# Conditioned block with state-space, convolution and attention branches and routed experts

A Trainium2 kernel in Tile, and a series of changes to it. Each change is traced through the code, then its result is given.

The kernel normalizes and modulates the input, runs state-space, convolution and attention branches, projects their joined outputs, and then routes tokens to 16 experts. Many float32 products, those of the experts among them, are formed on TensorE from high and low F32R parts: for the experts, ScalarE writes the high part, and VectorE or GpSimd subtracts to get the low part. In the expert section the sync queue loads raw weight blocks, `ahead` splits them into `weh` and `wel` tiles some pieces before they are used, and each expert uses 12 pieces. Tokens are gathered from `h2d` by indirect DMA, transposed and multiplied, and the weighted result is added into `out` by an accumulating indirect DMA. This section runs under `tc.manual_schedule()`, while the framework generates the semaphores and hands out the tile slots.

## The inputs

The reference program's inputs, by name, type and shape:

~~~text
x: float32 [1, 1024, 1024]
c: float32 [1, 1024]
ada_w: float32 [1, 1024, 6144]
ada_b: float32 [1, 6144]
norm1_g: float32 [1, 1024]
w_in: float32 [1, 1024, 2568]
forget_b: float32 [1, 8]
lam_re: float32 [1, 16, 64]
lam_im: float32 [1, 16, 64]
log_dt: float32 [1, 16]
ssm_b_re: float32 [1, 16, 64, 16]
ssm_b_im: float32 [1, 16, 64, 16]
ssm_c_re: float32 [1, 16, 16, 64]
ssm_c_im: float32 [1, 16, 16, 64]
ssm_d: float32 [1, 256]
glu_w: float32 [1, 256, 256]
glu_b: float32 [1, 256]
q_norm_g: float32 [1, 64]
k_norm_g: float32 [1, 64]
conv_w: float32 [1, 3, 256]
out_norm_g: float32 [1, 1024]
w_out: float32 [1, 1024, 1024]
norm2_g: float32 [1, 1024]
w_router: float32 [1024, 16]
router_bias: float32 [16]
w_gate: float32 [1, 16, 1024, 512]
w_up: float32 [1, 16, 1024, 512]
w_down: float32 [1, 16, 512, 1024]
~~~

## The kernel

This version passes the check below. Parts that the changes do not touch are left out, as marked.

~~~python
import math
from contextlib import ExitStack
import concourse.bass as bass
import concourse.tile as tile
from concourse import mybir
from concourse._compat import with_exitstack
F32 = mybir.dt.float32
F32R = mybir.dt.float32r
BF16 = mybir.dt.bfloat16
I32 = mybir.dt.int32
AF = mybir.ActivationFunctionType
ALU = mybir.AluOpType
AX = mybir.AxisListType
PSUM = bass.MemoryType.PSUM
DRAM = bass.MemoryType.DRAM
P = 128
S = 1024
D = 1024
NT = S // P
KD = D // P
EPS = 1e-6
NH = 8
HD = 64
NE = 16
DE = 512
MAGIC = 12582912.0
RAW = 5
def ap_of(t, off, dims):
    return bass.AP(tensor=t.tensor, offset=t.offset + off, ap=[list(d) for d in dims])
def block_kernel(tc, I, out, dbg=None, upto="all"):
    nc = tc.nc
    V, A, G, T = nc.vector, nc.scalar, nc.gpsimd, nc.tensor
    dump = dbg if dbg is not None else (lambda name, ap: None)
    stack = ExitStack()
    with stack:
        _emit(tc, nc, V, A, G, T, I, out, dump, upto, stack)
def _emit(tc, nc, V, A, G, T, I, out, dump, upto, stack):
    enter = stack.enter_context
    cp = enter(tc.tile_pool(name="cp", bufs=1, side="left"))
    dp = enter(tc.tile_pool(name="dp", bufs=1, space=DRAM))
    def new_stack():
        es = ExitStack()
        stack.callback(es.close)
        return es
    def tt(o, a, b, op, eng=None):
        (eng or V).tensor_tensor(o, a, b, op=op)
    def rsqrt(pool, a, tag):
        shp = list(a.shape)
        i = pool.tile(shp, I32, name=tag + "_i", tag=tag + "_i")
        y = pool.tile(shp, F32, name=tag + "_y", tag=tag + "_y")
        t = pool.tile(shp, F32, name=tag + "_t", tag=tag + "_t")
        V.tensor_scalar(i, a.bitcast(I32), 1, None, op0=ALU.logical_shift_right)
        V.tensor_scalar(y[:].bitcast(I32), i, -1.0, float(0x5F3759DF), op0=ALU.mult, op1=ALU.add)
        for _ in range(3):
            V.scalar_tensor_tensor(t, y, -0.5, y, op0=ALU.mult, op1=ALU.mult)
            V.tensor_tensor(t, t, a, op=ALU.mult)
            V.scalar_tensor_tensor(y, t, 1.5, y, op0=ALU.add, op1=ALU.mult)
        return y
    def rms_scale(pool, ss, n, tag):
        m = pool.tile(list(ss.shape), F32, name=tag + "_m", tag=tag + "_m")
        V.tensor_scalar(m, ss, 1.0 / n, EPS, op0=ALU.mult, op1=ALU.add)
        return rsqrt(pool, m[:], tag)
    identF = cp.tile([P, P], F32, name="identF")
# ... lines 64 to 66 left out
    identR = cp.tile([P, P], F32R, name="identR")
    V.tensor_copy(identR, identF)
    identB = cp.tile([P, P], BF16, name="identB")
    V.tensor_copy(identB, identF)
    onesF = cp.tile([P, P], F32, name="onesF")
    V.memset(onesF, 1.0)
    triF = cp.tile([P, P], F32, name="triF")
    G.affine_select(out=triF, in_=onesF, compare_op=ALU.is_ge, fill=0.0, base=0,
                    pattern=[[1, P]], channel_multiplier=-1)
    triS = cp.tile([P, P], F32, name="triS")
    tt(triS, triF, identF, ALU.subtract)
    maskF = cp.tile([P, P], F32, name="maskF")
# ... lines 79 to 81 left out
    maskB = cp.tile([P, P], BF16, name="maskB")
    V.tensor_copy(maskB, maskF)
    blkF = cp.tile([P, P], F32, name="blkF")
# ... lines 85 to 87 left out
    NPV = 48 + 8 + 8 + 8 + 6
    pv = cp.tile([P, NPV], F32, name="pv")
    prow = cp.tile([P, P], F32, name="prow")
# ... lines 91 to 97 left out
    c_act = cp.tile([P, 8], F32, name="c_act")
    c_in = cp.tile([P, 8], F32, name="c_in")
    nc.sync.dma_start(out=c_in, in_=I["c"].rearrange("o (p t) -> (o p) t", t=8))
    A.activation(c_act, c_in, AF.Silu)
    s1T = cp.tile([P, 8], F32, name="s1T")
    b1T = cp.tile([P, 8], F32, name="b1T")
    adaw = I["ada_w"].rearrange("(p t) n -> p t n", t=8)
    es_ps1 = new_stack()
    ps_mm = es_ps1.enter_context(tc.tile_pool(name="ps_mm", bufs=3, space=PSUM))
    ps_tp = es_ps1.enter_context(tc.tile_pool(name="ps_tp", bufs=3, space=PSUM))
    ps_ms = es_ps1.enter_context(tc.tile_pool(name="ps_ms", bufs=2, space=PSUM))
    es_h = new_stack()
    hp = es_h.enter_context(tc.tile_pool(name="hp", bufs=1, side="left"))
    hTh = hp.tile([P, KD, S], F32R, name="hTh")
    hTl = hp.tile([P, KD, S], F32R, name="hTl")
    with ExitStack() as es0:
        xp = es0.enter_context(tc.tile_pool(name="xp", bufs=4, side="left"))
        ap = es0.enter_context(tc.tile_pool(name="ap", bufs=6, side="left"))
        ac = es0.enter_context(tc.tile_pool(name="ac", bufs=1, side="left"))
        tp0 = es0.enter_context(tc.tile_pool(name="tp0", bufs=3, side="left"))
        pvp = ps_ms.tile([P, P], F32, name="pvp", tag="ms")
# ... lines 119 to 121 left out
        for half in (1, 0):
            acc = ac.tile([P, 1024], F32, name=f"acc{half}")
            accs[half] = acc
            for t in range(8):
                w = ap.tile([P, 1024], F32, name="adw", tag="adw")
                nc.sync.dma_start(out=w, in_=adaw[:, t, half * 1024:(half + 1) * 1024])
                if t == 0:
                    V.tensor_scalar(acc, w, c_act[:, 0:1], None, op0=ALU.mult)
                else:
                    V.scalar_tensor_tensor(acc, w, c_act[:, t:t + 1], acc, op0=ALU.mult, op1=ALU.add)
        sump = ps_ms.tile([P, 16], F32, name="sump", tag="ms")
# ... lines 133 to 142 left out
        for i in range(NT):
            xt = xp.tile([P, D], F32, name="xt", tag="xt")
            nc.gpsimd.dma_start(out=xt, in_=I["x"][i * P:(i + 1) * P, :])
            sq = tp0.tile([P, D], F32, name="sq", tag="sq", bufs=1)
            ss = tp0.tile([P, 1], F32, name="ss", tag="ss")
# ... lines 148 to 151 left out
            if i % 4 == 3:
                half = i // 4
                for k in range(KD):
                    pt = ps_tp.tile([P, 512], F32, name="pt", tag="tp")
                    for j in range(4):
                        T.transpose(pt[:, j * P:(j + 1) * P], xn_t[half * 4 + j][:, k * P:(k + 1) * P], identF)
                    h32 = tp0.tile([P, 512], F32, name="h32", tag="h32")
# ... lines 159 to 167 left out
    def load_split(pool, src, n, tag, kn=KD, raw_k=2, raw_bufs=3, bufs=2, scale=None):
        hi = pool.tile([P, kn, n], F32R, name=tag + "h", tag=tag + "h", bufs=bufs)
        lo = pool.tile([P, kn, n], F32R, name=tag + "l", tag=tag + "l", bufs=bufs)
        parts = src if isinstance(src, list) else [src]
        for k0 in range(0, kn, raw_k):
            raw = pool.tile([P, raw_k, n], F32, name=tag + "r", tag=tag + "r", bufs=raw_bufs)
# ... lines 174 to 178 left out
            for k in range(raw_k):
                kk = k0 + k
                if scale is None:
                    A.activation(hi[:, kk, :], raw[:, k, :], AF.Copy)
                    tt(lo[:, kk, :], raw[:, k, :], hi[:, kk, :].bitcast(F32), ALU.subtract)
                else:
                    A.activation(hi[:, kk, :], raw[:, k, :], AF.Copy, scale=scale[:, kk:kk + 1])
                    V.scalar_tensor_tensor(lo[:, kk, :], raw[:, k, :], scale[:, kk:kk + 1],
                                           hi[:, kk, :].bitcast(F32), op0=ALU.mult, op1=ALU.subtract)
        return hi, lo
    def mm3(o, sh, sl, mh, ml, kn=KD):
        for k in range(kn):
            T.matmul(o, lhsT=sh(k), rhs=mh(k), start=(k == 0), stop=False)
            T.matmul(o, lhsT=sl(k), rhs=mh(k), start=False, stop=False)
        for k in range(kn):
            T.matmul(o, lhsT=sh(k), rhs=ml(k), start=False, stop=(k == kn - 1))
    es_s5 = new_stack()
    s5 = es_s5.enter_context(tc.tile_pool(name="s5", bufs=1, side="right"))
    sm = es_s5.enter_context(tc.tile_pool(name="sm", bufs=1, side="right"))
    cnt = [0]
    def small(shape=(P, 8), dt=F32):
        cnt[0] += 1
        return sm.tile(list(shape), dt, name=f"sm{cnt[0]}")
    def ld8(nm):
        t = small()
        nc.gpsimd.dma_start(out=t, in_=ap_of(I[nm], 0, [[1, P], [P, 8]]))
        return t
# ... lines 206 to 210 left out
    def mul(a, b, shape=(P, 8)):
        o = small(shape)
        tt(o, a, b, ALU.mult)
        return o
    def rnd(x, scale):
        o = small()
        V.tensor_scalar(o, x, scale, MAGIC, op0=ALU.mult, op1=ALU.add)
        V.tensor_scalar(o, o, MAGIC, None, op0=ALU.subtract)
        return o
# ... lines 220 to 283 left out
    def cmul(o_re, o_im, ar, ai, br, bi, t1, t2, eng=None):
        tt(t1, ar, br, ALU.mult, eng)
        tt(t2, ai, bi, ALU.mult, eng)
        tt(o_re, t1, t2, ALU.subtract, eng)
        tt(t1, ar, bi, ALU.mult, eng)
        tt(t2, ai, br, ALU.mult, eng)
        tt(o_im, t1, t2, ALU.add, eng)
# ... lines 291 to 305 left out
    br_, bi_ = s5.tile([P, 8, 16], F32, name="br_"), s5.tile([P, 8, 16], F32, name="bi_")
    for t_, nm in ((br_, "ssm_b_re"), (bi_, "ssm_b_im")):
        nc.gpsimd.dma_start(out=t_, in_=ap_of(I[nm], 0, [[16, P], [2048, 8], [1, 16]]))
    bbr, bbi = s5.tile([P, 8, 16], F32, name="bbr"), s5.tile([P, 8, 16], F32, name="bbi")
# ... lines 310 to 313 left out
    ct = s5.tile([P, 2, P], F32, name="ct")
    cl = s5.tile([P, 2, P], F32, name="cl")
# ... lines 316 to 319 left out
    pc = ps_ms.tile([P, 2, P], F32, name="pc", tag="ms")
# ... lines 321 to 327 left out
    car = s5.tile([P, 8, 9, 16], F32, name="car")
    can = s5.tile([P, 8, 9, 16], F32, name="can")
    ta = s5.tile([P, 8, 9, 16], F32, name="ta", tag="ta")
    tb = s5.tile([P, 8, 9, 16], F32, name="tb", tag="tb")
# ... lines 332 to 338 left out
    wbt = s5.tile([P, 2, 8, 8, 16], F32, name="wbt", tag="wv")
# ... lines 340 to 349 left out
    wb = s5.tile([P, 2, 8, P], F32, name="wb", tag="wx")
    for n in range(2):
        for r4 in range(2):
            pt = ps_tp.tile([P, 512], F32, name="pt", tag="tp")
# ... lines 354 to 357 left out
    gk = s5.tile([16, 16, 8, 16], F32, name="gk", tag="uy")
    gkv = gk[:].rearrange("p (r t) d h -> p t r (d h)", t=2)
    for two in range(2):
        sl = slice(64 * two, 64 * two + 64)
        for r4 in range(2):
            pg = ps_ms.tile([16, 4, P], F32, name="pg", tag="ms")
# ... lines 364 to 370 left out
    dsk = s5.tile([16, 16], F32, name="dsk")
    nc.gpsimd.dma_start(out=dsk, in_=ap_of(I["ssm_d"], 0, [[1, 16], [16, 16]]))
    dsd = s5.tile([16, 16, 16], F32, name="dsd")
    tt(dsd, dsk[:, :, None].to_broadcast([16, 16, 16]), identF[:16, None, :16].to_broadcast([16, 16, 16]), ALU.mult)
    tt(gk[:, :, 0, :], gk[:, :, 0, :], dsd, ALU.add)
    kt = s5.tile([P, 16, P], F32, name="kt")
# ... lines 377 to 389 left out
    tr = s5.tile([P, 8, P], F32, name="tr")
    ti = s5.tile([P, 8, P], F32, name="ti")
    dec = s5.tile([P, 8, P], F32, name="dec")
    t1 = s5.tile([P, 8, P], F32, name="t1", tag="ta")
    t2 = s5.tile([P, 8, P], F32, name="t2", tag="tb")
# ... lines 395 to 409 left out
    wp = es_w.enter_context(tc.tile_pool(name="wp", bufs=2, side="left"))
# ... lines 411 to 413 left out
    u_tok = s5.tile([P, 16, 8, 16], F32, name="u_tok", tag="uy")
    f_sb = s5.tile([P, NH, 8], F32, name="f_sb")
    for j in range(8):
        pm = ps_mm.tile([P, 512], F32, name="pm", tag="mm")
# ... lines 418 to 422 left out
    fb = s5.tile([P, NH], F32, name="fb")
    nc.gpsimd.dma_start(out=fb, in_=ap_of(I["forget_b"], 0, [[0, P], [1, NH]]))
    cumd = dp.tile([NH, S], F32, name="cumd")
    with tc.tile_pool(name="fp", bufs=1, side="left") as fp:
        fl = fp.tile([P, NH, 8], F32, name="fl")
        tt(fl, f_sb, fb[:, :, None].to_broadcast([P, NH, 8]), ALU.add)
        na = fp.tile([P, NH, 8], F32, name="na")
        V.scalar_tensor_tensor(na, fl, -1.0, fl, op0=ALU.mult, op1=ALU.min)
        ex = fp.tile([P, NH, 8], F32, name="ex")
        A.activation(ex, na, AF.Exp)
        dn = fp.tile([P, NH, 8], F32, name="dn")
        V.tensor_scalar(dn, ex, 2.0, None, op0=ALU.add)
        V.reciprocal(dn, dn)
        sv = fp.tile([P, NH, 8], F32, name="sv")
        tt(sv, ex, dn, ALU.mult)
        s2 = fp.tile([P, NH, 8], F32, name="s2")
        tt(s2, sv, sv, ALU.mult)
        q = fp.tile([P, NH, 8], F32, name="q")
# ... lines 441 to 446 left out
        lf = fp.tile([P, NH, 8], F32, name="lf")
        V.scalar_tensor_tensor(lf, q, -2.0, fl, op0=ALU.mult, op1=ALU.add)
        d0 = fp.tile([P, NH, 8], F32, name="d0")
        V.memset(d0, 1.0)
        V.memset(d0[:, :, 0:1], 0.0)
        cu = fp.tile([P, NH, 8], F32, name="cu")
        V.tensor_tensor_scan(cu[:].rearrange("p h j -> p (h j)"), d0[:].rearrange("p h j -> p (h j)"),
                             lf[:].rearrange("p h j -> p (h j)"), 0.0, op0=ALU.mult, op1=ALU.add)
        tot = fp.tile([P, NH], F32, name="tot")
        V.tensor_copy(tot, cu[:, :, 7])
        po = ps_ms.tile([P, NH], F32, name="po", tag="ms")
        T.matmul(po, lhsT=triS, rhs=tot, start=True, stop=True)
        offs = fp.tile([P, NH], F32, name="offs")
        V.tensor_copy(offs, po)
        nq = fp.tile([P, NH, 8], F32, name="nq")
# ... lines 462 to 465 left out
    ug = s5.tile([P, 16, P], F32, name="ug")
    for r4 in range(4):
        pt = ps_tp.tile([P, 512], F32, name="pt", tag="tp")
# ... lines 469 to 471 left out
    vv = s5.tile([P, 2, 8, P], F32, name="vv", tag="wv")
    vr, vi = vv[:, 0], vv[:, 1]
    for r2 in range(4):
        px = ps_ms.tile([P, 2, 2, P], F32, name="px", tag="ms")
# ... lines 476 to 484 left out
    xx = s5.tile([P, 2, 8, P], F32, name="xx", tag="wx")
# ... lines 486 to 497 left out
    ys = s5.tile([P, 8, 256], F32, name="ys", tag="uy")
    ysv = ys[:].rearrange("p j (r t h) -> p t r j h", t=2, h=16)
    for two in range(2):
        sl = slice(64 * two, 64 * two + 64)
        for r4 in range(2):
            py = ps_ms.tile([P, 4, P], F32, name="py", tag="ms")
# ... lines 504 to 516 left out
    yd = dp.tile([S, 256], F32, name="yd")
    gluw = s5.tile([P, 2, 256], F32, name="gluw")
    nc.gpsimd.dma_start(out=gluw, in_=I["glu_w"].rearrange("(k p) n -> p k n", p=P))
    glub = s5.tile([P, 256], F32, name="glub")
    nc.gpsimd.dma_start(out=glub, in_=ap_of(I["glu_b"], 0, [[0, P], [1, 256]]))
    gt = s5.tile([P, 2, 8, P], F32, name="gt", tag="ug")
    for k in range(2):
        for j4 in range(2):
            pt = ps_tp.tile([P, 512], F32, name="pt", tag="tp")
# ... lines 526 to 528 left out
    yq = s5.tile([P, 8, 256], F32, name="yq", tag="wx")
    for j2 in range(4):
        pm = ps_ms.tile([P, 2, 256], F32, name="pgl", tag="ms")
# ... lines 532 to 539 left out
    ssy = s5.tile([P, 32], F32, name="ssy")
# ... lines 541 to 546 left out
    cd = dp.tile([2, P, S], F32, name="cd")
    with tc.tile_pool(name="cv", bufs=1, side="left") as cv:
        hcs = cv.tile([P, 2, S], F32, name="hcs")
        zt = cv.tile([P, 2, S + 2], F32, name="zt")
        V.memset(zt[:, :, 0:2], 0.0)
        for nm, c0 in (("hc", 1800), ("cg", 2312), ("bg", 2056)):
            wh, wl = load_split(wp, w_in[:, :, c0:c0 + 256], 264 - 8, "w")
            for cc in range(2):
                for hf in range(2):
                    sl = slice(hf * 512, hf * 512 + 512)
                    cs_ = slice(cc * P, cc * P + P)
                    pm = ps_mm.tile([P, 512], F32, name="pm", tag="mm")
# ... lines 559 to 562 left out
                    elif nm == "cg":
                        tt(zt[:, cc, 2 + hf * 512:514 + hf * 512], pm, hcs[:, cc, sl], ALU.mult)
                    else:
                        tt(hcs[:, cc, sl], pm, hcs[:, cc, sl], ALU.mult)
                if nm == "cg":
# ... lines 568 to 573 left out
        for cc in range(2):
            for hf in range(2):
                sl = slice(hf * 512, hf * 512 + 512)
                A.activation(zt[:, cc, sl], hcs[:, cc, sl], AF.Square)
                pn = ps_mm.tile([P, 512], F32, name="pn", tag="mm")
# ... lines 579 to 589 left out
    kv = es_kv.enter_context(tc.tile_pool(name="kv", bufs=1, side="right"))
    kT = kv.tile([P, NH, S], F32R, name="kT")
    vs = kv.tile([P, NH, NT, P], F32R, name="vs")
    qd = dp.tile([S, 512], F32, name="qd")
    modd = dp.tile([1, 4096], F32, name="modd")
    with tc.tile_pool(name="pk", bufs=2, side="left") as pk:
        for b_ in range(8):
            c0 = 2048 + b_ * 512
            acc = pk.tile([P, 512], F32, name="acc2", tag="acc2", bufs=1)
            for t in range(8):
                w = pk.tile([P, 512], F32, name="adw2", tag="adw2", bufs=3)
                nc.gpsimd.dma_start(out=w, in_=adaw[:, t, c0:c0 + 512])
                if t == 0:
                    V.tensor_scalar(acc, w, c_act[:, 0:1], None, op0=ALU.mult)
                else:
                    V.scalar_tensor_tensor(acc, w, c_act[:, t:t + 1], acc, op0=ALU.mult, op1=ALU.add)
            pr = ps_ms.tile([1, 512], F32, name="pr", tag="ms")
            T.matmul(pr, lhsT=onesF[:, 0:1], rhs=acc, start=True, stop=True)
            row = pk.tile([1, 512], F32, name="row", tag="row", bufs=1)
# ... lines 609 to 611 left out
        gq = pk.tile([P, HD], F32, name="gq", bufs=1)
        gk_ = pk.tile([P, HD], F32, name="gk_", bufs=1)
# ... lines 614 to 616 left out
        def tok(i):
            return slice(i * P, (i + 1) * P)
        def project(c0, i, wh, wl):
            pm = ps_mm.tile([P, 512], F32, name="pm", tag="mm")
            mm3(pm[:, :256], lambda k: hTh[:, k, tok(i)], lambda k: hTl[:, k, tok(i)],
                lambda k: wh[:, k, :], lambda k: wl[:, k, :])
            return pm
        for which, base in (("k", 768), ("v", 1280), ("q", 256)):
            for hg in range(2):
                wh, wl = load_split(wp, w_in[:, :, base + hg * 256:base + hg * 256 + 256], 256, "w")
                for i4 in range(2):
                    if which != "v":
                        r32 = pk.tile([P, 16, HD], F32, name="r32", tag="r32")
                        sq = pk.tile([P, 16, HD], F32, name="sq", tag="sq", bufs=1)
                        ss = pk.tile([P, 16], F32, name="ss", tag="ss")
# ... lines 632 to 641 left out
                    if which == "v":
                        continue
                    V.tensor_reduce(ss, sq, axis=AX.X, op=ALU.add)
                    rs = rms_scale(pk, ss[:], HD, "rk")
                    tt(r32, r32, rs[:, :, None].to_broadcast([P, 16, HD]), ALU.mult)
# ... lines 647 to 652 left out
                    ks = pk.tile([P, 16, P], F32R, name="ks", tag="ks", bufs=1)
                    A.activation(ks[:, :, 0:HD], r32, AF.Copy)
                    tt(ks[:, :, HD:P], r32, ks[:, :, 0:HD].bitcast(F32), ALU.subtract)
                    for h in range(4):
                        pt = ps_tp.tile([P, 512], F32R, name="ptk", tag="tp")
# ... lines 658 to 669 left out
    op_ = es_o.enter_context(tc.tile_pool(name="op_", bufs=1, side="left"))
    o_all = op_.tile([P, NT, NH, HD], F32, name="o_all")
    l_all = op_.tile([P, NT, NH], F32, name="l_all")
    wo_src = I["w_out"].rearrange("(k p) n -> p k n", p=P)
    es_wo = new_stack()
    wo = es_wo.enter_context(tc.tile_pool(name="wo", bufs=1, side="left"))
    wos = [load_split(wo, wo_src[:, :, 0:512], 512, "wo0", raw_bufs=2, bufs=1, scale=ogT)]
    with ExitStack() as esa:
        pa = esa.enter_context(tc.tile_pool(name="pa", bufs=2, side="left"))
        ps_s = esa.enter_context(tc.tile_pool(name="ps_s", bufs=2, space=PSUM))
        ps_t = esa.enter_context(tc.tile_pool(name="ps_t", bufs=3, space=PSUM))
        ps_o = esa.enter_context(tc.tile_pool(name="ps_o", bufs=1, space=PSUM))
        def prep_q(qb, hg):
            q32 = pa.tile([P, 4, HD], F32, name="q32", tag="q32", bufs=3)
            nc.sync.dma_start(out=q32, in_=qd[qb * P:(qb + 1) * P, hg * 256:hg * 256 + 256].rearrange(
                "p (h d) -> p h d", d=HD))
            qs = pa.tile([P, 4, 3, HD], F32R, name="qs", tag="qs", bufs=2)
# ... lines 687 to 689 left out
            qt = pa.tile([P, 2, 4, P], F32R, name="qt", tag="qt", bufs=4)
            qf = qs[:].rearrange("p h s d -> p h (s d)")
            for n in range(2):
                pt = ps_t.tile([P, 512], F32R, name="ptq", tag="t")
                for h in range(4):
                    T.transpose(pt[:, h * P:(h + 1) * P], qf[:, h, n * HD:n * HD + P], identR)
                (A.copy if n else V.tensor_copy)(qt[:, n].rearrange("p h q -> p (h q)"), pt[:].bitcast(F32))
            return qt
        for m in range(4):
            W = 256 * (m + 1)
            for hg in range(2):
                qts = [prep_q(2 * m + b, hg) for b in range(2)]
                for h4 in range(4):
                    h = hg * 4 + h4
                    nq = pa.tile([P, S], F32, name="nqb", tag="nqb")
                    nc.sync.dma_start(out=nq[:, :W], in_=ap_of(cumd, h * S, [[0, P], [1, W]]))
                    ps = []
                    for b in range(2):
                        qb = 2 * m + b
                        w = P * (qb + 1)
                        sp = ps_s.tile([P, S], F32, name="sp", tag="s")
# ... lines 711 to 717 left out
                        lg = pa.tile([P, S], F32, name="lg", tag="lg", bufs=4)
                        mx = pa.tile([P, 1], F32, name="mx", tag="mx", bufs=4)
# ... lines 720 to 724 left out
                    po = ps_o.tile([P, 256], F32, name="po", tag="o")
                    for kp in range(m + 1):
                        last = kp == m
                        pt = ps_t.tile([P, 512], F32, name="ptp", tag="t")
                        for kb in range(2):
                            for b in range(2):
                                if last and kb == 1 and b == 0:
                                    continue
                                c0 = kb * 256 + (b * P if not (last and kb) else 0)
                                k0 = (2 * kp + kb) * P
                                T.transpose(pt[:, c0:c0 + P], ps[b][:, k0:k0 + P], identF)
                        n = 384 if last else 512
                        ph = pa.tile([P, 512], F32R, name="ph", tag="ph", bufs=3)
                        pl = pa.tile([P, 512], F32R, name="pl", tag="pl", bufs=3)
                        A.activation(ph[:, :n], pt[:, :n], AF.Copy)
                        tt(pl[:, :n], pt[:, :n], ph[:, :n].bitcast(F32), ALU.subtract)
                        for kb in range(2):
                            k = 2 * kp + kb
                            o_, r_ = (slice(P, 256), slice(256, 384)) if last and kb else (slice(0, 256), slice(kb * 256, kb * 256 + 256))
                            T.matmul(po[:, o_], lhsT=vs[:, h, k, :], rhs=ph[:, r_], start=(k == 0), stop=False)
                            T.matmul(po[:, o_], lhsT=vs[:, h, k, :], rhs=pl[:, r_], start=False, stop=bool(last and kb))
                    ot = pa.tile([P, 256], F32, name="ot", tag="ot", bufs=2)
                    A.activation(ot, po, AF.Copy)
                    pt = ps_t.tile([P, 512], F32, name="ptp", tag="t")
# ... lines 749 to 754 left out
        for m in range(2):
            sl = slice(m * 4, m * 4 + 4)
            ov = o_all[:, sl].rearrange("p i h d -> p (i h) d")
            sq = pa.tile([P, 32, HD], F32, name="sqo", tag="sqo", bufs=1)
            A.activation(sq, ov, AF.Square)
            ss = pa.tile([P, 32], F32, name="sso", tag="sso")
            V.tensor_reduce(ss, sq, axis=AX.X, op=ALU.add)
            lv = l_all[:, sl].rearrange("p i h -> p (i h)")
            l2 = pa.tile([P, 32], F32, name="l2", tag="l2")
# ... lines 764 to 771 left out
    h2d = dp.tile([S, D], F32, name="h2d")
    es_m = new_stack()
    mo = es_m.enter_context(tc.tile_pool(name="mo", bufs=1, side="right"))
    lgt = mo.tile([P, NT, NE], F32, name="lgt")
    with ExitStack() as esw:
        pw = esw.enter_context(tc.tile_pool(name="pw", bufs=2, side="left"))
        ps_w = esw.enter_context(tc.tile_pool(name="ps_w", bufs=4, space=PSUM))
        ps_y = esw.enter_context(tc.tile_pool(name="ps_y", bufs=3, space=PSUM))
        ps_r = esw.enter_context(tc.tile_pool(name="ps_r", bufs=1, space=PSUM))
        wos.append(load_split(pw, wo_src[:, :, 512:1024], 512, "wo1", raw_bufs=2, bufs=1, scale=ogT))
        wr = pw.tile([P, KD, NE], F32, name="wr", bufs=1)
        nc.gpsimd.dma_start(out=wr, in_=I["w_router"].rearrange("(k p) e -> p k e", p=P))
        rows = []
        for n, nm in enumerate(("g1r", "b2r", "s2r")):
            r = pw.tile([P, D], F32, name=nm, bufs=1)
# ... lines 787 to 789 left out
        n2r = pw.tile([P, D], F32, name="n2r", tag="sq", bufs=1)
        nc.gpsimd.dma_start(out=n2r, in_=ap_of(I["norm2_g"], 0, [[0, P], [1, D]]))
        V.scalar_tensor_tensor(s2r, s2r, 1.0, n2r, op0=ALU.add, op1=ALU.mult)
        for i in range(NT):
            ysm = pw.tile([P, 256], F32, name="ysm", tag="ysm")
            nc.sync.dma_start(out=ysm, in_=yd[i * P:(i + 1) * P, :])
            cvt = pw.tile([P, 2, P], F32, name="cvt", tag="cvt")
            nc.sync.dma_start(out=cvt, in_=cd[:, :, i * P:(i + 1) * P].rearrange("k p t -> p k t"))
            xt = pw.tile([P, D], F32, name="xt2", tag="xt2")
            nc.sync.dma_start(out=xt, in_=I["x"][i * P:(i + 1) * P, :])
            yh = pw.tile([P, KD, P], F32R, name="yh", tag="yh", bufs=2)
            yl = pw.tile([P, KD, P], F32R, name="yl", tag="yl", bufs=2)
            of = o_all[:, i].rearrange("p h d -> p (h d)")
            for k0, n in ((0, 2), (2, 4)):
                pt = ps_y.tile([P, 512], F32, name="pty", tag="y")
                for k in range(n):
                    src = ysm[:, k * P:(k + 1) * P] if k0 == 0 else of[:, k * P:(k + 1) * P]
                    T.transpose(pt[:, k * P:(k + 1) * P], src, identF)
                yv = yh[:, k0:k0 + n, :].rearrange("p k t -> p (k t)")
# ... lines 809 to 812 left out
            x1 = pw.tile([P, D], F32, name="x1", tag="x1")
            for n in range(2):
                pm = ps_w.tile([P, 512], F32, name="pmw", tag="w")
# ... lines 816 to 821 left out
            sq = pw.tile([P, D], F32, name="sqw", tag="sq", bufs=1)
            ss = pw.tile([P, 1], F32, name="ssw", tag="ssw")
            A.activation(sq, x1, AF.Square, accum_out=ss)
            rs = rms_scale(pw, ss[:], D, "rw")
            h2 = pw.tile([P, D], F32, name="h2", tag="h2")
# ... lines 827 to 829 left out
            hT = pw.tile([P, KD, P], F32, name="h2T", tag="h2T", bufs=1)
            for k0 in (0, 4):
                pt = ps_y.tile([P, 512], F32, name="pty", tag="y")
# ... lines 833 to 835 left out
            pl = ps_r.tile([P, NE], F32, name="plr", tag="r")
# ... lines 837 to 845 left out
    with ExitStack() as esr:
        pr_ = esr.enter_context(tc.tile_pool(name="pr_", bufs=1, side="left"))
        ps_q = esr.enter_context(tc.tile_pool(name="ps_q", bufs=1, space=PSUM))
        rbb = pr_.tile([P, NE], F32, name="rbb")
        nc.gpsimd.dma_start(out=rbb, in_=ap_of(I["router_bias"], 0, [[0, P], [1, NE]]))
        def rt(name, *shape):
            return pr_.tile([P, *shape], F32, name=name)
# ... lines 853 to 860 left out
        gs = rt("gs", NT, 4)
        V.tensor_reduce(gs[:].rearrange("p t g -> p (t g)"), pairs, axis=AX.X, op=ALU.max)
        desc = rt("desc", NE)
        descI = pr_.tile([P, NE], I32, name="descI")
        G.iota(descI, pattern=[[-1, NE]], base=NE, channel_multiplier=0)
        V.tensor_copy(desc, descI)
        def first_max(x, n, nm):
            mx = rt(nm + "m", NT)
            V.tensor_reduce(mx, x, axis=AX.X, op=ALU.max)
            key = rt(nm + "k", NT, n)
            tt(key, x, mx[:, :, None].to_broadcast([P, NT, n]), ALU.is_equal)
            tt(key, key, desc[:, None, 0:n].to_broadcast([P, NT, n]), ALU.mult)
            V.tensor_reduce(mx, key, axis=AX.X, op=ALU.max)
            oh = rt(nm + "o", NT, n)
            tt(oh, key, mx[:, :, None].to_broadcast([P, NT, n]), ALU.is_equal)
            return oh
# ... lines 877 to 889 left out
        ws = rt("ws", NT)
        V.tensor_reduce(ws, wt, axis=AX.X, op=ALU.add)
        V.reciprocal(ws, ws)
        tt(wt, wt, ws[:, :, None].to_broadcast([P, NT, NE]), ALU.mult)
# ... lines 894 to 900 left out
        pcs = ps_q.tile([P, NT * NE], F32, name="pcs")
        T.matmul(pcs, lhsT=triF, rhs=fl_(mask), start=True, stop=False)
        T.matmul(pcs, lhsT=onesF, rhs=fl_(pre), start=False, stop=True)
        pn_ = ps_q.tile([P, NE], F32, name="pn_")
        T.matmul(pn_, lhsT=onesF, rhs=total, start=True, stop=True)
        tokI = pr_.tile([P, NT], I32, name="tokI")
# ... lines 907 to 918 left out
        slot = mo.tile([P, NE, NT], F32, name="slot")
        tt(slot[:].rearrange("p e t -> p t e"), cs1, ns, ALU.add)
        cnt_i = mo.tile([1, 3, NE], I32, name="cnt_i")
        cf = pr_.tile([1, 3, NE], F32, name="cf")
# ... lines 923 to 930 left out
        V.memset(cf[:, 2, :], 0.0)
        V.tensor_reduce(cf[:, 2, 0:1], big[0:1, :], axis=AX.X, op=ALU.add)
        V.tensor_copy(cnt_i, cf)
        cols = mo.tile([P, NE, NT, 5], BF16, name="cols")
# ... lines 935 to 945 left out
        iotaI = pr_.tile([P, 192], I32, name="iotaI")
        G.iota(iotaI, pattern=[[1, 192]], base=0, channel_multiplier=0)
        iota = mo.tile([P, 192], BF16, name="iota")
        V.tensor_copy(iota, iotaI)
        ii = mo.tile([P, 64], F32, name="ii")
# ... lines 951 to 954 left out
    pool = es_m.enter_context(tc.tile_pool(name="px", bufs=1, side="left"))
    wpool = es_m.enter_context(tc.tile_pool(name="wx", bufs=16, side="left"))
    ps_x = es_m.enter_context(tc.tile_pool(name="ps_x", bufs=3, space=PSUM))
    ps_g = es_m.enter_context(tc.tile_pool(name="ps_g", bufs=2, space=PSUM))
    ps_d = es_m.enter_context(tc.tile_pool(name="ps_d", bufs=2, space=PSUM))
    ps_l = es_m.enter_context(tc.tile_pool(name="ps_l", bufs=1, space=PSUM))
    es_m.enter_context(tc.manual_schedule())
    g2r = pool.tile([P, D], F32, name="g2r")
    nc.scalar.dma_start(out=g2r, in_=ap_of(modd, 3 * D, [[0, P], [1, D]]))
    raws, pieces = {}, {}
    def load_raw(e, n):
        raw = wpool.tile([P, 2, 512], F32, name="wer", tag="wer", bufs=RAW)
        if n < 8:
            w = I["w_gate" if n < 4 else "w_up"][e].rearrange("(k p) f -> p k f", p=P)
            k = 2 * (n % 4)
            nc.sync.dma_start(out=raw, in_=w[:, k:k + 2, :])
        else:
            w = I["w_down"][e]
            k = n - 8
            nc.sync.dma_start(out=raw[:].rearrange("p a b -> p (a b)"), in_=w[k * P:(k + 1) * P, :])
        raws[e, n] = raw
    def split_piece(e, n):
        raw = raws.pop((e, n))
        hi = wpool.tile([P, 2, 512], F32R, name="weh", tag="weh")
        lo = wpool.tile([P, 2, 512], F32R, name="wel", tag="wel")
        for q in range(2):
            A.activation(hi[:, q, :], raw[:, q, :], AF.Copy)
            eng = G if (q == 1 and n % 2 == 1) else V
            tt(lo[:, q, :], raw[:, q, :], hi[:, q, :].bitcast(F32), ALU.subtract, eng)
        pieces[e, n] = hi, lo
    order = [(e, n) for e in range(NE) for n in range(12)]
    at = [0, 0]
    def ahead(loads, splits):
        for _ in range(splits):
            if at[1] < len(order):
                while at[0] <= at[1]:
                    load_raw(*order[at[0]])
                    at[0] += 1
                split_piece(*order[at[1]])
                at[1] += 1
            if at[0] < min(len(order), at[1] + RAW):
                load_raw(*order[at[0]])
                at[0] += 1
        while loads and at[0] < min(len(order), at[1] + RAW):
            load_raw(*order[at[0]])
            at[0] += 1
            loads -= 1
    def onehot(cur, n):
        oh = pool.tile([P, NT, n], BF16, name="oh", tag="oh")
        for t in range(NT):
            V.tensor_scalar(oh[:, t, :], iota[:, :n], cur[:, t:t + 1], None, op0=ALU.is_equal)
        return oh
    def lookup(e, oh, small):
        n = 1 + small
        pk_ = ps_l.tile([P, 2, 5], F32, name="pk_", tag="l")
# ... lines 1010 to 1016 left out
        lk = pool.tile([P, 2, 8], F32, name="lk", tag="lk")
        V.tensor_copy(lk[:, :n, 0:5], pk_[:, :n])
        idx = pool.tile([P, 2], I32, name="idx", tag="idx", bufs=3)
        V.scalar_tensor_tensor(idx[:, :n], lk[:, :n, 0], float(P), lk[:, :n, 1], op0=ALU.mult, op1=ALU.add)
        wgt = pool.tile([P, 2], F32, name="wgt", tag="wgt", bufs=3)
        V.tensor_reduce(wgt[:, :n], lk[:, :n, 2:5], axis=AX.X, op=ALU.add)
        return idx, wgt
    def gather(ix, n, tag):
        xg = pool.tile([P, D], F32, name=tag, tag=tag)
        G.indirect_dma_start(out=xg[:n, :], out_offset=None, in_=h2d[:, :],
                             in_offset=bass.IndirectOffsetOnAxis(ap=ix[:n, :], axis=0))
        return xg
    def scatter_add(y, ix, n):
        G.indirect_dma_start(out=out[:, :], out_offset=bass.IndirectOffsetOnAxis(ap=ix[:n, :], axis=0),
                             in_=y[:n, :], in_offset=None, compute_op=ALU.add)
    def x_tiles():
        return (pool.tile([P, KD, P], F32R, name="xh", tag="xh", bufs=2),
                pool.tile([P, KD, P], F32R, name="xl", tag="xl"))
    def x_T(xg, k0):
        pt = ps_x.tile([P, 512], F32, name="ptx", tag="x")
        for k in range(4):
            T.transpose(pt[:, k * P:(k + 1) * P], xg[:, (k0 + k) * P:(k0 + k + 1) * P], identF)
        return pt
    def x_split(x, pt, k0):
        hv = x[0][:, k0:k0 + 4, :].rearrange("p k t -> p (k t)")
        A.activation(hv, pt, AF.Copy)
        tt(x[1][:, k0:k0 + 4, :].rearrange("p k t -> p (k t)"), pt, hv.bitcast(F32), ALU.subtract)
    def up_half(e, x, j, k, pg):
        hi, lo = pieces[e, j * 4 + k // 2]
        q = k % 2
        T.matmul(pg, lhsT=x[0][:, k, :], rhs=hi[:, q, :], start=(k == 0), stop=False)
        T.matmul(pg, lhsT=x[1][:, k, :], rhs=hi[:, q, :], start=False, stop=False)
        T.matmul(pg, lhsT=x[0][:, k, :], rhs=lo[:, q, :], start=False, stop=(k == KD - 1))
    def hid_T(hid):
        pt = ps_x.tile([P, 512], F32, name="pth", tag="x")
        for k in range(4):
            T.transpose(pt[:, k * P:(k + 1) * P], hid[:, k * P:(k + 1) * P], identF)
        return pt
    def h_split(pt):
        hh = pool.tile([P, 4, P], F32R, name="hh", tag="hh")
        hl = pool.tile([P, 4, P], F32R, name="hl", tag="hl")
        hv = hh[:].rearrange("p k t -> p (k t)")
        A.activation(hv, pt, AF.Copy)
        tt(hl[:].rearrange("p k t -> p (k t)"), pt, hv.bitcast(F32), ALU.subtract)
        return hh, hl
    def down_mm(e, h):
        pds = []
        for n in range(2):
            pd = ps_d.tile([P, 512], F32, name="pd", tag="d")
            for k in range(4):
                hi, lo = pieces[e, 8 + k]
                T.matmul(pd, lhsT=h[0][:, k, :], rhs=hi[:, n, :], start=(k == 0), stop=False)
                T.matmul(pd, lhsT=h[0][:, k, :], rhs=lo[:, n, :], start=False, stop=False)
            for k in range(4):
                T.matmul(pd, lhsT=h[1][:, k, :], rhs=pieces[e, 8 + k][0][:, n, :], start=False, stop=(k == 3))
            pds.append(pd)
        return pds
    def y_out(pds, wgt):
        y = pool.tile([P, D], F32, name="y", tag="y")
        for n in range(2):
            sl = slice(n * 512, n * 512 + 512)
            V.scalar_tensor_tensor(y[:, sl], pds[n], wgt, g2r[:, sl], op0=ALU.mult, op1=ALU.mult)
        return y
    def small_block(e, idx, wgt, xg):
        xp = pool.tile([P, KD, P], F32R, name="xp", tag="xh", bufs=2)
        pt = ps_x.tile([P, 8, 64], F32, name="pts", tag="x")
        for k in range(KD):
            T.transpose(pt[:, k, :], xg[:64, k * P:(k + 1) * P], identF[:64, :64])
        A.activation(xp[:, :, 0:64], pt, AF.Copy)
        tt(xp[:, :, 64:P], pt, xp[:, :, 0:64].bitcast(F32), ALU.subtract)
        pt = ps_x.tile([P, 2, 4, 64], F32, name="ptg", tag="x")
        gu = []
        for j in range(2):
            pg = ps_g.tile([P, 512], F32, name="pgs", tag="g")
# ... lines 1091 to 1094 left out
            sb = pool.tile([P, 512], F32, name="sb", tag="hid", bufs=2)
            for n in range(2):
                sl = slice(n * 256, n * 256 + 256)
                (V.tensor_copy if n else A.copy)(sb[:, sl], pg[:, sl])
            gu.append(sb)
        for j in range(2):
            for k in range(4):
                T.matmul(pt[:, j, k, :], lhsT=gu[j][:, k * P:(k + 1) * P], rhs=ii, start=True, stop=True)
        hs = pool.tile([P, 4, 64], F32, name="hs", tag="hs")
        A.activation(hs, pt[:, 0], AF.Silu)
        tt(hs, hs, pt[:, 1], ALU.mult)
        hp_ = pool.tile([P, 4, P], F32R, name="hp_", tag="hh")
        A.activation(hp_[:, :, 0:64], hs, AF.Copy)
        tt(hp_[:, :, 64:P], hs, hp_[:, :, 0:64].bitcast(F32), ALU.subtract)
        pds = []
        for n in range(2):
            pd = ps_d.tile([P, 512], F32, name="pds", tag="d")
            for k in range(4):
                hi, lo = pieces[e, 8 + k]
                T.matmul(pd, lhsT=hp_[:, k, :], rhs=hi[:, n, :], start=(k == 0), stop=False)
                T.matmul(pd, lhsT=hp_[:, k, :], rhs=lo[:, n, :], start=False, stop=(k == 3))
            pds.append(pd)
        y = y_out(pds, wgt[:, 1:2])
        y2 = pool.tile([64, D], F32, name="y2", tag="y2")
        nc.scalar.dma_start(out=y2, in_=y[64:P, :])
        scatter_add(y, idx[:, 1:2], 64)
        scatter_add(y2, idx[:, 1:2], 64)
    look = {}
    ahead(RAW, 0)
    for e in range(2):
        look[e] = lookup(e, onehot(slot[:, e, :], 192), True)
        if e == 0:
            xg, xgs = gather(look[0][0][:, 0:1], P, "xg"), gather(look[0][0][:, 1:2], 64, "xgs")
    ahead(0, 2)
    x = x_tiles()
    for k0 in (0, 4):
        x_split(x, x_T(xg, k0), k0)
    ahead(0, 10)
    for e in range(NE):
        more = e + 1 < NE
        idx, wgt = look[e]
        few = nc.values_load(cnt_i[:, 0, e:e + 1], min_val=0, max_val=1)
        with tc.If(few > 0):
            small_block(e, idx, wgt, xgs)
        if more:
            nidx = look[e + 1][0]
            xg, xgs = gather(nidx[:, 0:1], P, "xg"), gather(nidx[:, 1:2], 64, "xgs")
        pg = [ps_g.tile([P, 512], F32, name="pg", tag="g") for _ in range(2)]
        ahead(0, 4)
        if e + 2 < NE:
            oh = onehot(slot[:, e + 2, :], 192)
        for k in range(KD):
            up_half(e, x, 0, k, pg[0])
            if k % 2:
                ahead(0, 1)
        hid = pool.tile([P, 512], F32, name="hid", tag="hid", bufs=2)
        A.activation(hid, pg[0], AF.Silu)
        for k in range(KD):
            up_half(e, x, 1, k, pg[1])
            if k in (1, 3, 5):
                ahead(0, 1)
        tt(hid, hid, pg[1], ALU.mult)
        if more:
            nx = x_tiles()
            px0 = x_T(xg, 0)
            x_split(nx, px0, 0)
        if e + 2 < NE:
            look[e + 2] = lookup(e + 2, oh, True)
        h = h_split(hid_T(hid))
        if more:
            x_split(nx, x_T(xg, 4), 4)
        pds = down_mm(e, h)
        ahead(0, 1)
        scatter_add(y_out(pds, wgt[:, 0:1]), idx[:, 0:1], P)
# ... lines 1169 to 1171 left out
    with tc.If(many > 0):
        for e in range(NE):
            n_b = nc.values_load(cnt_i[:, 1, e:e + 1], min_val=1, max_val=NT)
            with tc.If(n_b > 1):
# ... lines 1176 to 1178 left out
                cur = pool.tile([P, NT], F32, name="cur", tag="cur")
                V.tensor_copy(cur, slot[:, e, :])
                with tc.For_i(1, n_b, 1):
                    V.tensor_scalar(cur, cur, float(-P), None, op0=ALU.add)
                    idx, wgt = lookup(e, onehot(cur, P), False)
                    xg = gather(idx[:, 0:1], P, "xg")
                    x = x_tiles()
                    for k0 in (0, 4):
                        x_split(x, x_T(xg, k0), k0)
                    pg = [ps_g.tile([P, 512], F32, name="pg", tag="g") for _ in range(2)]
                    for j in range(2):
                        for k in range(KD):
                            up_half(e, x, j, k, pg[j])
                    hid = pool.tile([P, 512], F32, name="hid", tag="hid", bufs=2)
                    A.activation(hid, pg[0], AF.Silu)
                    tt(hid, hid, pg[1], ALU.mult)
                    pds = down_mm(e, h_split(hid_T(hid)))
                    scatter_add(y_out(pds, wgt[:, 0:1]), idx[:, 0:1], P)
    es_m.close()
_INS = ['x', 'c', 'ada_w', 'ada_b', 'norm1_g', 'w_in', 'forget_b', 'lam_re', 'lam_im', 'log_dt',
        'ssm_b_re', 'ssm_b_im', 'ssm_c_re', 'ssm_c_im', 'ssm_d', 'glu_w', 'glu_b', 'q_norm_g', 'k_norm_g',
        'conv_w', 'out_norm_g', 'w_out', 'norm2_g', 'w_router', 'router_bias', 'w_gate', 'w_up', 'w_down']
_WHOLE = ('c', 'w_router', 'router_bias')
def kernel(**inputs):
# ... lines 1203 to 1207 left out
    for name in _INS:
        a = _np.ascontiguousarray(_np.asarray(inputs[name]))
        arrays[f"in_{name}_dram"] = a
        t = nc.dram_tensor(f"in_{name}_dram", a.shape, mybir.dt.from_np(a.dtype), kind="ExternalInput").ap()
        aps[name] = t if name in _WHOLE else t[0]
    o = nc.dram_tensor("out_0_dram", (1, S, D), F32, kind="ExternalOutput").ap()
    with tile.TileContext(nc) as tc:
# ... lines 1215 to 1218 left out
~~~

## The check

Each version is built for the chip and then run in the instruction-level simulator with its race detector on. The run must end, and the outputs must be finite and agree with the reference within bounds. A version can fail by a data race (a PSUM bank conflict among them), a semaphore race, a deadlock, NaN or inf, wrong values, a read of memory that it has not written, or a refusal by the build. The simulator fills memory that was never written with NaN and refuses most reads of bytes that still belong to an earlier tile. Tile gives a tile its slot at its first write; tiles of one tag take their slots in the order in which the code first writes them, while other ready work may be reordered; a deadlock over slots is found when the kernel is built.

## Change 1, to the kernel above

~~~diff
--- before.py
+++ after.py
@@ -24,7 +24,7 @@
 NE = 16
 DE = 512
 MAGIC = 12582912.0
-RAW = 5
+RAW = 8
 def ap_of(t, off, dims):
     return bass.AP(tensor=t.tensor, offset=t.offset + off, ap=[list(d) for d in dims])
 def block_kernel(tc, I, out, dbg=None, upto="all"):
@@ -1022,13 +1022,13 @@
         V.tensor_reduce(wgt[:, :n], lk[:, :n, 2:5], axis=AX.X, op=ALU.add)
         return idx, wgt
     def gather(ix, n, tag):
-        xg = pool.tile([P, D], F32, name=tag, tag=tag)
+        xg = pool.tile([P if n == P else 64, D], F32, name="xg", tag=tag)
         G.indirect_dma_start(out=xg[:n, :], out_offset=None, in_=h2d[:, :],
                              in_offset=bass.IndirectOffsetOnAxis(ap=ix[:n, :], axis=0))
         return xg
-    def scatter_add(y, ix, n):
-        G.indirect_dma_start(out=out[:, :], out_offset=bass.IndirectOffsetOnAxis(ap=ix[:n, :], axis=0),
-                             in_=y[:n, :], in_offset=None, compute_op=ALU.add)
+    def scatter_add(y, ix):
+        G.indirect_dma_start(out=out[:, :], out_offset=bass.IndirectOffsetOnAxis(ap=ix, axis=0),
+                             in_=y, in_offset=None, compute_op=ALU.add)
     def x_tiles():
         return (pool.tile([P, KD, P], F32R, name="xh", tag="xh", bufs=2),
                 pool.tile([P, KD, P], F32R, name="xl", tag="xl"))
@@ -1072,7 +1072,7 @@
             pds.append(pd)
         return pds
     def y_out(pds, wgt):
-        y = pool.tile([P, D], F32, name="y", tag="y")
+        y = pool.tile([P, D], F32, name="y", tag="xg")
         for n in range(2):
             sl = slice(n * 512, n * 512 + 512)
             V.scalar_tensor_tensor(y[:, sl], pds[n], wgt, g2r[:, sl], op0=ALU.mult, op1=ALU.mult)
@@ -1115,10 +1115,8 @@
                 T.matmul(pd, lhsT=hp_[:, k, :], rhs=lo[:, n, :], start=False, stop=(k == 3))
             pds.append(pd)
         y = y_out(pds, wgt[:, 1:2])
-        y2 = pool.tile([64, D], F32, name="y2", tag="y2")
-        nc.scalar.dma_start(out=y2, in_=y[64:P, :])
-        scatter_add(y, idx[:, 1:2], 64)
-        scatter_add(y2, idx[:, 1:2], 64)
+        scatter_add(y[0:64, :], idx[0:64, 1:2])
+        scatter_add(y[64:P, :], idx[0:64, 1:2])
     look = {}
     ahead(RAW, 0)
     for e in range(2):
@@ -1140,19 +1138,18 @@
             nidx = look[e + 1][0]
             xg, xgs = gather(nidx[:, 0:1], P, "xg"), gather(nidx[:, 1:2], 64, "xgs")
         pg = [ps_g.tile([P, 512], F32, name="pg", tag="g") for _ in range(2)]
-        ahead(0, 4)
+        ahead(0, 3)
         if e + 2 < NE:
             oh = onehot(slot[:, e + 2, :], 192)
+        ahead(0, 1)
         for k in range(KD):
             up_half(e, x, 0, k, pg[0])
-            if k % 2:
-                ahead(0, 1)
+        ahead(0, 2)
         hid = pool.tile([P, 512], F32, name="hid", tag="hid", bufs=2)
         A.activation(hid, pg[0], AF.Silu)
         for k in range(KD):
             up_half(e, x, 1, k, pg[1])
-            if k in (1, 3, 5):
-                ahead(0, 1)
+        ahead(0, 2)
         tt(hid, hid, pg[1], ALU.mult)
         if more:
             nx = x_tiles()
@@ -1164,8 +1161,8 @@
         if more:
             x_split(nx, x_T(xg, 4), 4)
         pds = down_mm(e, h)
-        ahead(0, 1)
-        scatter_add(y_out(pds, wgt[:, 0:1]), idx[:, 0:1], P)
+        ahead(0, 4)
+        scatter_add(y_out(pds, wgt[:, 0:1])[:], idx[:, 0:1])
         if more:
             x = nx
     many = nc.values_load(cnt_i[:, 2, 0:1], min_val=0, max_val=NE)
@@ -1193,7 +1190,7 @@
                     A.activation(hid, pg[0], AF.Silu)
                     tt(hid, hid, pg[1], ALU.mult)
                     pds = down_mm(e, h_split(hid_T(hid)))
-                    scatter_add(y_out(pds, wgt[:, 0:1]), idx[:, 0:1], P)
+                    scatter_add(y_out(pds, wgt[:, 0:1])[:], idx[:, 0:1])
     es_m.close()
 _INS = ['x', 'c', 'ada_w', 'ada_b', 'norm1_g', 'w_in', 'forget_b', 'lam_re', 'lam_im', 'log_dt',
         'ssm_b_re', 'ssm_b_im', 'ssm_c_re', 'ssm_c_im', 'ssm_d', 'glu_w', 'glu_b', 'q_norm_g', 'k_norm_g',
~~~

The change raises `RAW` to 8, moves `y` onto tag `xg`, drops `y2` so that `scatter_add` reads both halves of `y` directly, makes the `xgs` tile 64 partitions, and regroups the `ahead` calls. Two things are to be checked: whether every `weh`/`wel` slot's last matmul precedes the split that reuses it, and whether every read of a gathered `xg` precedes the write of `y` into its slot.

Before the loop, 12 splits fill 12 of the 16 `weh`/`wel` slots. Each trip uses up 12 pieces and, but for the last, makes 3 + 1 + 2 + 2 + 4 = 12 splits. The first four take the four spare slots, later those of pieces 8 to 11 of the expert before, last read in its `down_mm`. The next four take pieces 0 to 3, finished by the loop over `up_half(e, x, 0, k, pg[0])`. The last four take pieces 4 to 7, finished by `up_half(e, x, 1, k, pg[1])`. Every such matmul stands above the split that reuses its slot. `RAW` sets both the number of `wer` slots and the lead of the loads, so each load after a split takes the slot of the piece just split.

Tag `xg` has one slot, since pool `px` has `bufs=1`. Expert 0's tile is read by both `x_T` calls before the loop. Each later tile of that loop is gathered in trip `e` and read by `x_T(xg, 0)` and `x_T(xg, 4)` above `pds = down_mm(e, h)`, and `y_out` stands below; the overflow loop under `many > 0` also reads its `xg` above its `y_out`. The next writer waits for the `scatter_add` reads of `y`. In `small_block` both halves add to the same rows; each names `out[:, :]`, so the second is ordered after the first.

Verdict: it passes the check.

Result: the version passed the check.

## Change 2, on top of change 1

~~~diff
--- before.py
+++ after.py
@@ -24,7 +24,7 @@
 NE = 16
 DE = 512
 MAGIC = 12582912.0
-RAW = 8
+RAW = 5
 def ap_of(t, off, dims):
     return bass.AP(tensor=t.tensor, offset=t.offset + off, ap=[list(d) for d in dims])
 def block_kernel(tc, I, out, dbg=None, upto="all"):
~~~

The change lowers `RAW` from 8 to 5, which sets both the number of `wer` slots and how far `load_raw` runs ahead of `split_piece`. Two things are to be checked: whether `ahead` never has more than `RAW` unsplit pieces in `raws`, and whether each `split_piece` finds its own piece loaded before it reads `raw`.

`ahead(RAW, 0)` loads five pieces and leaves `at` at `[5, 0]`. Each split raises `at[1]` by one, and `at[0] < min(len(order), at[1] + RAW)` then admits one load. The entries in `raws` therefore go five, four, five until the 192 pieces run out. The load that follows the split of piece i is piece i + 5, and its slot among the five of `wer` is that of piece i. The two `A.activation` and two `tt` reads of piece i stand just above that load, and none of them needs it.

Loads and splits walk the same `order`. Before piece i is split, `at[0]` is i + 5, or 192 near the end, so `raws.pop((e, n))` finds its entry. The reads of `raw` wait for its load; the Trainium skill, "DMA: Bandwidth & Descriptors", says that the full semaphore count means all data has landed.

`RAW` does not enter the split counts. A trip before the last still makes 3 + 1 + 2 + 2 + 4 = 12 splits for 12 pieces used, so the 16 `weh` slots turn over without drift.

Verdict: it passes the check.

Result: the version passed the check.

## Change 3, on top of change 1

~~~diff
--- before.py
+++ after.py
@@ -1149,7 +1149,8 @@
         A.activation(hid, pg[0], AF.Silu)
         for k in range(KD):
             up_half(e, x, 1, k, pg[1])
-        ahead(0, 2)
+            if k in (1, 3, 5):
+                ahead(0, 1)
         tt(hid, hid, pg[1], ALU.mult)
         if more:
             nx = x_tiles()
~~~

The change replaces the `ahead(0, 2)` after the second `up_half` loop with an `ahead(0, 1)` inside that loop at `k` of 1, 3 and 5. Two things are to be checked: whether each `load_raw` takes a `wer` slot whose `split_piece` comes earlier in the code, and whether each `split_piece` takes `weh` and `wel` slots whose last matmul comes earlier in the code, for every expert.

After each split, `ahead` loads the piece eight places further on, while pieces remain. Its `wer` slot is that of the piece just split, whose reads stand above it, so the loads are in order as long as the splits proceed.

A trip now makes 3 + 1 + 2 + 3 + 4 = 13 splits but uses 12 pieces. On entry to trip `e` = 4 there have been 12 + 4 × 13 = 64 splits. The eight up to `k` = 3 of the second loop make 72, which covers experts 0 to 5. The split at `k` = 5 is piece (6, 0). The 16 `weh` slots hold (4, 8) to (4, 11) and all 12 pieces of expert 5.

Piece (4, 8) is released only by `down_mm(e, h)`. That needs `h`, written by `A.activation(hv, pt, AF.Copy)` in `h_split`. Under `tc.manual_schedule()` this stands behind the split on ScalarE, whose queue is strict FIFO per the Trainium skill, "PSUM — Partial Sum Buffer". The split waits for `down_mm`, and `down_mm` waits behind the split. The raws (6, 0) to (6, 7) fill all eight `wer` slots, so the next `load_raw` waits too.

Verdict: it deadlocks.

Result: the version deadlocked.

~~~text
DeadlockException: Deadlock detected!
Tile weh_9517 (needed by I-9519, InstActivation from kernel.py::981) is waiting for a slot of tag 'weh' (without tag= or offset=, a tile's tag is its name) of pool 'wx' (bufs=16); all of that tag's slots are held by weh_9102, weh_9118, weh_9132, weh_9146, weh_9243, weh_9251, weh_9259, weh_9267, weh_9400, weh_9408, weh_9416, weh_9433, weh_9465, weh_9473, weh_9489, weh_9503.
Tile wer_9523 (needed by I-9524, InstDMACopy from kernel.py::974) is waiting for a slot of tag 'wer' (without tag= or offset=, a tile's tag is its name) of pool 'wx' (bufs=8); all of that tag's slots are held by wer_9406, wer_9414, wer_9422, wer_9439, wer_9471, wer_9479, wer_9495, wer_9509.
If the tiles on a line above must be live at the same time, raise bufs= for their tag or give some of them another tag.
[cut]
~~~

## Change 4, to the kernel above

~~~diff
--- before.py
+++ after.py
@@ -1072,7 +1072,7 @@
             pds.append(pd)
         return pds
     def y_out(pds, wgt):
-        y = pool.tile([P, D], F32, name="y", tag="y")
+        y = pool.tile([P, D], F32, name="y", tag="xg")
         for n in range(2):
             sl = slice(n * 512, n * 512 + 512)
             V.scalar_tensor_tensor(y[:, sl], pds[n], wgt, g2r[:, sl], op0=ALU.mult, op1=ALU.mult)
~~~

The change gives the `y` tile in `y_out` the tag `xg`, so that it shares the single slot of the gathered `xg` tile. Two things are to be checked: whether both `x_T` reads of `xg` precede the `y_out` write that takes the slot, and whether the `scatter_add` and `y2` copy that read `y` finish before the next `gather` writes the slot.

Pool `px` has `bufs=1` and neither `gather` nor `y_out` passes `bufs`, so tag `xg` has one slot. The tile of expert 0 is gathered before the loop and read there by `x_T(xg, k0)` for `k0` of 0 and 4. In trip `e` the tile of expert `e + 1` is gathered after `small_block`, and `x_T(xg, 0)` and `x_T(xg, 4)` stand above `pds = down_mm(e, h)`. The trip's `y_out` follows `down_mm`, and the next `small_block` comes in the next trip. Both transposing passes therefore come before either write of `y`. The overflow loop under `many > 0` also reads its `xg` above its `y_out`.

In `small_block`, `y` is read by `nc.scalar.dma_start(out=y2, in_=y[64:P, :])` and by `scatter_add(y, idx[:, 1:2], 64)`. The second scatter reads `y2`, which has its own tag. The gather below takes the slot once both reads of `y` are complete. The trip's main `y` has one reader, the `scatter_add` with `P` rows, and the next tile of the tag waits for it. These DMAs need only `y`, `idx` and earlier writes, so the waits all point upward in the code.

Verdict: it passes the check.

Result: the version passed the check.
